# A change to a kernel

A Trainium2 kernel in Tile. Each change is traced through the code before it is run; then its result is given, and at the end why.

## The inputs

From the reference program:

~~~python
D_MODEL = 1024
BATCH = 1
SEQ = 512
DEPTH = 2
GRID_W = 64
CTX_LEN = 256
HEAD_DIM = 64
D_FF = 4 * D_MODEL
NORM_EPS = 1e-6
ROPE_BASE = 10000.0
NEG_INF = -1e30
GROUP_W = D_MODEL // 4
D_MIX = 4 * GROUP_W
NA_HEADS = GROUP_W // HEAD_DIM
WIN_H = 8
WIN_W = 16
NA_QBLK_W = 16
NA_KSPAN_W = 32
SWA_HEADS = GROUP_W // HEAD_DIM
SWA_KV_HEADS = 2
SWA_WINDOW = 128
SWA_BLOCK = 128
MLA_HEADS = 4
MLA_Q_LORA = 256
MLA_KV_LORA = 128
MLA_NOPE = 64
MLA_ROPE = 32
MLA_V = GROUP_W // MLA_HEADS
MLA_BLOCK = 128
SSD_INNER = GROUP_W
SSD_HEAD_DIM = 64
SSD_HEADS = SSD_INNER // SSD_HEAD_DIM
SSD_GROUPS = 2
SSD_STATE = 128
SSD_CONV = 5
SSD_CHUNK = 128
SSD_CONV_CH = SSD_INNER + 2 * SSD_GROUPS * SSD_STATE
NA_IN = 3 * NA_HEADS * HEAD_DIM
SWA_IN = (SWA_HEADS + 2 * SWA_KV_HEADS) * HEAD_DIM
MLA_IN = MLA_Q_LORA + MLA_KV_LORA + MLA_ROPE
SSD_IN = SSD_INNER + SSD_CONV_CH + 2 * SSD_HEADS
N_IN = NA_IN + SWA_IN + MLA_IN + SSD_IN
kernel_name = "hybrid_parallel_groups_dit_block"
~~~

The reference program's inputs, by name, type and shape:

~~~text
x: float32 [1, 512, 1024]
c: float32 [1, 1024]
ctx: float32 [1, 256, 1024]
c_ctx: float32 [1024]
w_mod: float32 [2, 1024, 6144]
b_mod: float32 [2, 6144]
g_norm1: float32 [2, 1024]
w_in: float32 [2, 1024, 2728]
na_rpb: float32 [2, 4, 15, 31]
swa_sink: float32 [2, 4]
mla_g_q: float32 [2, 256]
mla_g_kv: float32 [2, 128]
mla_w_uq: float32 [2, 256, 384]
mla_w_ukv: float32 [2, 128, 512]
ssd_conv_w: float32 [2, 5, 768]
ssd_conv_b: float32 [2, 768]
ssd_dt_bias: float32 [2, 2, 4]
ssd_a_log: float32 [2, 2, 4]
ssd_d: float32 [2, 4]
ssd_g_norm: float32 [2, 256]
w_out: float32 [2, 1024, 1024]
g_norm2: float32 [2, 1024]
w_mlp1: float32 [2, 1024, 4096]
w_mlp2: float32 [2, 4096, 1024]
g_final: float32 [1024]
~~~

## The kernel

This version passes the check below. Parts that the changes do not touch are left out, as marked.

~~~python
from contextlib import ExitStack
import concourse.bass as bass
import concourse.tile as tile
from concourse import mybir
from concourse._compat import with_exitstack
F32 = mybir.dt.float32
F32R = mybir.dt.float32r
I32 = mybir.dt.int32
AF = mybir.ActivationFunctionType
ALU = mybir.AluOpType
AX = mybir.AxisListType
P = 128
KD = 8
SEQ = 512
CTX = 256
T = SEQ + CTX
DEPTH = 2
EPS = 1e-6
BIG = 1e30
GW = 64
GH = 8
IN_BLOCKS = (
    [("xbc", i, 1952 + 128 * i) for i in range(6)]
    + [("z", i, 1696 + 128 * i) for i in range(2)]
    + [("cq", i, 1280 + 128 * i) for i in range(2)]
    + [("ckv", 0, 1536)]
    + [("sq", i, 768 + 128 * i) for i in range(2)]
    + [("sk", 0, 1024)]
    + [("nq", i, 128 * i) for i in range(2)]
    + [("nk", i, 256 + 128 * i) for i in range(2)]
)
BLK = {(g, i): n for n, (g, i, _) in enumerate(IN_BLOCKS)}
NB = 424
VEC = {}
_at = 0
for _n, _w in (("b_mod", 48), ("g1", 8), ("g2", 8), ("gf", 8), ("g_q", 2), ("g_kv", 1), ("conv_b", 6),
               ("conv_w", 30), ("ssd_g", 2), ("d_skip", 2), ("sink", 4), ("a_log", 8), ("dt_bias", 8)):
    VEC[_n] = (_at, _at + _w)
    _at += _w
NVEC = _at
NU = 39
OS, OM, ON, OD = 0, 2, 4, 6
REUSE = 3
WARM = (0,)
FM = 4
FB = 1
NAHEAD = (2, 4)
PACE = (6, 4, 4)
CON = {}
_at = 0
for _n, _w in (("ident", 128), ("up", 128), ("lo", 128), ("perm_s", 128), ("perm_m", 128), ("band", 384),
               ("krc", 128), ("krs", 128), ("sel", 2)):
    CON[_n] = (_at, _at + _w)
    _at += _w
NCON = _at
@with_exitstack
def kernel_body(ctx: ExitStack, tc: tile.TileContext, D: dict, out: bass.AP, dbg=None):
    nc = tc.nc
    V = nc.vector
    A = nc.scalar
    G = nc.gpsimd
    PE = nc.tensor
    counter = [0]
    def nm(s):
        counter[0] += 1
        return f"{s}_{counter[0]}"
    cp = ctx.enter_context(tc.tile_pool(name="cp", bufs=1))
    wp = ctx.enter_context(tc.tile_pool(name="wp", bufs=3))
    up = ctx.enter_context(tc.tile_pool(name="up", bufs=NU))
    kp = ctx.enter_context(tc.tile_pool(name="kp", bufs=1))
    sp = ctx.enter_context(tc.tile_pool(name="sp", bufs=2))
    ps_s = ctx.enter_context(tc.tile_pool(name="ps_s", bufs=2, space=bass.MemoryType.PSUM))
    ps_t = ctx.enter_context(tc.tile_pool(name="ps_t", bufs=4, space=bass.MemoryType.PSUM))
    def unit(tag, name, dtype=F32):
        if tag == "u":
            return up.tile([P, T], dtype, tag="u", name=name)
        return kp.tile([P, 776], dtype, tag=tag, name=name, bufs={"pr": 4, "pT": 3, "q": 3}[tag])
    def pss():
        return ps_s.tile([P, 1024], F32, tag="s", name=nm("pS"))
    def pst():
        return ps_t.tile([P, 512], F32, tag="t", name=nm("pt"))
    con = cp.tile([P, NCON], F32, tag="con", name="con")
    G.dma_start(con, D["con"])
    cv = {k: con[:, a:b] for k, (a, b) in CON.items()}
    ident = cv["ident"]
    ones = cp.tile([P, P], F32, tag="ones", name="ones")
    V.memset(ones, 1.0)
    zeros = cp.tile([P, 256], F32, tag="zeros", name="zeros")
    V.memset(zeros, 0.0)
    vecs = []
    for l in range(DEPTH):
        t = cp.tile([P, NVEC], F32, tag=f"vec{l}", name=f"vec{l}")
        G.dma_start(t, D["vec"][l])
        vecs.append({k: t[:, a:b] for k, (a, b) in VEC.items()})
        vecs[l]["conv"] = t[:, VEC["conv_b"][0]:VEC["conv_w"][1]]
    craw = cp.tile([P, KD, 2], F32, tag="craw", name="craw")
    nc.sync.dma_start(craw, D["cT"])
    cact = cp.tile([P, KD, 32], F32, tag="cact", name="cact")
    V.memset(cact, 0.0)
    cth = cp.tile([P, KD, 2], F32, tag="cth", name="cth")
    A.activation(cth, craw, AF.Tanh, scale=0.5)
    V.tensor_scalar(craw, craw, 0.5, None, ALU.mult)
    V.scalar_tensor_tensor(cact[:, :, 0:2], cth, 1.0, craw, ALU.add, ALU.mult)
    mods = [cp.tile([P, 48, 2], F32, tag=f"mod{l}", name=f"mod{l}") for l in range(DEPTH)]
    gsc = [cp.tile([P, 2, KD, 2], F32, tag=f"gsc{l}", name=f"gsc{l}") for l in range(DEPTH)]
    def mod_steps(l):
        steps = []
        for grp in range(1 if l == 0 else 0, 3):
            box = {}
            for k in range(KD):
                def step(grp=grp, k=k, box=box):
                    if k == 0:
                        box["ps"] = pst()
                    ws = []
                    for hf in range(2):
                        w = wp.tile([P, 1024], F32, tag="wr", name=nm("wm"))
                        c0 = grp * 2048 + hf * 1024
                        nc.sync.dma_start(w, D["w_mod"][l, k * P:(k + 1) * P, c0:c0 + 1024])
                        ws.append(w)
                    for g in range(4):
                        PE.matmul(box["ps"][32 * g:32 * g + 32, :], cact[:, k, :],
                                  ws[g // 2][:, (g % 2) * 512:(g % 2) * 512 + 512],
                                  start=k == 0, stop=k == KD - 1)
                    if k == KD - 1:
                        m = unit("q", nm("msb"))
                        A.copy(m[:, 0:512], box["ps"])
                        pt = pst()
                        for t in range(4):
                            PE.transpose(pt[:, t * P:(t + 1) * P], m[:, t * P:(t + 1) * P], ident)
                        dst = mods[l][:, grp * 16:(grp + 1) * 16, :].rearrange("p (g t) r -> p t g r", t=4)
                        src = pt.rearrange("p (t g c) -> p t g c", t=4, c=32)[:, :, :, 0:2]
                        V.tensor_copy(dst, src)
                        mv = mods[l][:, grp * 16:(grp + 1) * 16, :]
                        b = vecs[l]["b_mod"][:, grp * 16:(grp + 1) * 16]
                        V.tensor_tensor(mv, mv, b[:, :, None].to_broadcast([P, 16, 2]), ALU.add)
                        if grp == 0:
                            V.tensor_scalar(gsc[l][:, 0], mods[l][:, 8:16, :], 1.0, None, ALU.add)
                            V.tensor_tensor(gsc[l][:, 0], gsc[l][:, 0],
                                            vecs[l]["g1"][:, :, None].to_broadcast([P, KD, 2]), ALU.mult)
                        if grp == 2:
                            V.tensor_scalar(gsc[l][:, 1], mods[l][:, 32:40, :], 1.0, None, ALU.add)
                            V.tensor_tensor(gsc[l][:, 1], gsc[l][:, 1],
                                            vecs[l]["g2"][:, :, None].to_broadcast([P, KD, 2]), ALU.mult)
                steps.append(step)
        return steps
    def split_w(raw, shape, pool, th, tl, bufs=None):
        kw = {"bufs": bufs} if bufs else {}
        wh = pool.tile(shape, F32R, tag=th, name=nm(th), **kw)
        wl = pool.tile(shape, F32R, tag=tl, name=nm(tl), **kw)
        A.copy(wh, raw)
        V.tensor_tensor(wl, raw, wh.bitcast(F32), ALU.subtract)
        return wh, wl
    def load_w(src, nk):
        raw = wp.tile([P, nk, P], F32, tag="wr", name=nm("wr"))
        nc.sync.dma_start(raw, src)
        return split_w(raw, [P, nk, P], wp, "wh", "wl")
    def segs_of(full):
        return [(0, 0, SEQ), (1, SEQ, CTX)] if full else [(0, 0, SEQ)]
    def dense(src, acts, segs, evac, ks=range(KD), w=None):
        k0, nk = min(ks), max(ks) - min(ks) + 1
        wh, wl = w or load_w(src[:, k0:k0 + nk, :], nk)
        for s, c0, n in segs:
            ps = pst()
            mm = [(wh, 0, k) for k in ks] + [(wl, 0, k) for k in ks] + [(wh, 1, k) for k in ks]
            for i, (w, a, k) in enumerate(mm):
                PE.matmul(ps[:, :n], w[:, k - k0, :], acts[k][a][:, c0:c0 + n],
                          start=i == 0, stop=i == len(mm) - 1)
            evac(s, c0, n, ps[:, :n])
        return wh, wl
    def merge(*gens):
        gens = [[g, 0, n] for g, n in gens]
        while gens:
            g = min(gens, key=lambda x: (x[1] + 0.5) / x[2])
            try:
                next(g[0])
                g[1] += 1
            except StopIteration:
                gens.remove(g)
    def rsqrt_small(y, ss, n, tag):
        u = sp.tile([P, n], F32, tag=tag + "u", name=nm("rsu"))
        V.tensor_scalar(y.bitcast(I32), ss.bitcast(I32), -0.5, 1597463007.0, ALU.mult, ALU.add)
        for _ in range(3):
            V.tensor_tensor(u, y, y, ALU.mult)
            V.scalar_tensor_tensor(u, u, -0.5, ss, ALU.mult, ALU.mult)
            V.scalar_tensor_tensor(y, u, 1.5, y, ALU.add, ALU.mult)
    def rstd_col(sq, width, n_feat):
        nt = width // P
        pst_ = pst()
        for t in range(nt):
            PE.matmul(pst_[:, t:t + 1], sq[:, t * P:(t + 1) * P], ones[:, 0:1], start=True, stop=True)
        ss = sp.tile([P, nt], F32, tag=f"ss{nt}", name=nm("ss"))
        V.tensor_scalar(ss, pst_[:, :nt], 1.0 / n_feat, EPS, ALU.mult, ALU.add)
        rs = sp.tile([P, nt], F32, tag=f"rs{nt}", name=nm("rs"))
        rsqrt_small(rs, ss, nt, f"r{nt}")
        return rs
    def bcast(rs, width):
        nt = width // P
        pb = pss() if width > 512 else pst()
        for t in range(nt):
            PE.matmul(pb[:, t * P:(t + 1) * P], rs[:, t:t + 1].to_broadcast([P, P]), ident, start=True, stop=True)
        return pb
    def rstd_bcast(sq, width, n_feat):
        return bcast(rstd_col(sq, width, n_feat), width)
    def norm_seg(h, c0, n, order, acts, gs=None, shift=None, r=0, final=None):
        cs = slice(c0, c0 + n)
        acc = None
        for d in order:
            q = unit("q", nm("sq"))
            A.activation(q[:, :n], h[d][:, cs], AF.Square)
            if acc is None:
                acc = q
            else:
                G.tensor_tensor(acc[:, :n], acc[:, :n], q[:, :n], ALU.add)
            yield
        rs = rstd_col(acc, n, 1024)
        yield
        pb = bcast(rs, n)
        yield
        if final is not None:
            for d in order:
                final(d, cs, pb[:, :n])
                yield
            return
        if not acts:
            acts.extend((unit("u", nm("ah"), F32R), unit("u", nm("al"), F32R)) for _ in range(KD))
        for d in range(KD):
            t = unit("pr", nm("xn"))
            V.scalar_tensor_tensor(t[:, :n], h[d][:, cs], gs[:, d, r:r + 1], pb[:, :n], ALU.mult, ALU.mult)
            A.activation(acts[d][0][:, cs], t[:, :n], AF.Identity, bias=shift[:, d, r:r + 1])
            V.scalar_tensor_tensor(acts[d][1][:, cs], t[:, :n], shift[:, d, r:r + 1],
                                   acts[d][0][:, cs].bitcast(F32), ALU.add, ALU.subtract)
            yield
    def split_o(o, W):
        ah = unit("u", nm("oh"), F32R)
        al = unit("u", nm("ol"), F32R)
        A.copy(ah[:, :W], o[:, :W])
        V.tensor_tensor(al[:, :W], o[:, :W], ah[:, :W].bitcast(F32), ALU.subtract)
        return ah, al
    def dump(name, a):
        if dbg is not None and name in dbg:
            nc.sync.dma_start(dbg[name], a)
    turn = [0.0, 0.7]
    def evac(dst, src):
        turn[0] += turn[1]
        if turn[0] >= 1.0:
            turn[0] -= 1.0
            A.copy(dst, src)
        else:
            V.tensor_copy(dst, src)
    anchors = []
    LAG = 3
    def behind(fn, lag=LAG):
        if len(anchors) >= lag:
            with tc.issue_after(anchors[-lag]):
                fn()
        else:
            fn()
    def attend(q, k, parts, sinks, vt, put, sgn=-1.0):
        tabs = any(t is not None for _, _, t in parts)
        nkt = sum(n for _, n, _ in parts) // P
        probs = []
        m2 = sp.tile([P, 2], F32, tag="m2", name=nm("m2"), bufs=4)
        s2 = sp.tile([P, 2], F32, tag="s2", name=nm("s2"), bufs=4)
        at, off = [], 0
        for k0, n, tab in parts:
            at.append((0 if off == 0 else 512, off, n, tab))
            off += n
        pss2 = [pss(), pss()]
        mms = [(base + c, k0 + c, min(512, n - c)) for (base, _, n, _), (k0, _, _) in zip(at, parts)
               for c in range(0, n, 512)]
        for to, k0, w in mms:
            for a in range(2):
                PE.matmul(pss2[a][:, to:to + w], q[a], k[a][:, k0:k0 + w], start=True, stop=True)
        for a in range(2):
            ps, pr = pss2[a], unit("pr", nm("pr"))
            mcol = m2[:, a:a + 1]
            if tabs:
                first = BIG if sinks is None else sinks[a]
                for i, (base, o0, n, tab) in enumerate(reversed(at)):
                    V.tensor_tensor_reduce(pr[:, o0:o0 + n], ps[:, base:base + n],
                                           zeros[:, :n] if tab is None else tab[a], -sgn,
                                           first if i == 0 else m2x, ALU.add, ALU.min,
                                           mcol if i == len(at) - 1 else (m2x := sp.tile([P, 1], F32, tag="m2x", name=nm("mx"), bufs=4)))
                src = pr[:, :off]
            else:
                if sgn < 0:
                    V.tensor_reduce(mcol, ps[:, :off], AX.X, ALU.min)
                else:
                    V.tensor_reduce(mcol, ps[:, :off], AX.X, ALU.max, negate=True)
                if sinks is not None:
                    V.tensor_tensor(mcol, mcol, sinks[a], ALU.min)
                src = ps[:, :off]
            A.activation(pr[:, :off], src, AF.Exp, scale=-1.0 if tabs else sgn, bias=mcol, accum_out=s2[:, a:a + 1])
            if sinks is not None:
                e1 = sp.tile([P, 1], F32, tag="e1", name=nm("e1"), bufs=4)
                A.activation(e1, sinks[a], AF.Exp, scale=-1.0, bias=mcol)
                V.tensor_tensor(s2[:, a:a + 1], s2[:, a:a + 1], e1, ALU.add)
            V.reciprocal(s2[:, a:a + 1], s2[:, a:a + 1])
            A.activation(pr[:, :off], pr[:, :off], AF.Copy, scale=s2[:, a:a + 1])
            probs.append(pr)
        pts = []
        for a in range(2):
            pT = unit("pT", nm("pT"))
            for g0 in range(0, nkt, 4):
                n = min(4, nkt - g0)
                pt = pst()
                for i in range(n):
                    PE.transpose(pt[:, i * P:(i + 1) * P], probs[a][:, (g0 + i) * P:(g0 + i + 1) * P], ident)
                evac(pT[:, g0 * P:(g0 + n) * P], pt[:, :n * P])
            pts.append(pT)
        pv = pst()
        for t in range(nkt):
            for a in range(2):
                last_mm = PE.matmul(pv[64 * a:64 * a + 64, :P], vt(a, t), pts[a][:, t * P:(t + 1) * P],
                                    start=t == 0, stop=t == nkt - 1)
        anchors.append(last_mm.ins)
        put(pv[:, :P])
    dp = ctx.enter_context(tc.tile_pool(name="dp", bufs=1, space=bass.MemoryType.DRAM))
    h = []
    HQ = (nc.sync, nc.scalar)
    for d in range(KD):
        t = unit("u", nm("h"))
        HQ[d % len(HQ)].dma_start(t, D["hT"][d * P:(d + 1) * P, :])
        h.append(t)
    todo = mod_steps(0)
    def more(n=1):
        for _ in range(n):
            if todo:
                todo.pop(0)()
    hold_src = [D["hT"][d * P:(d + 1) * P, :] for d in range(KD)]
    acts = []
    def warm(n):
        ps = pst()
        for _ in range(n):
            PE.matmul(ps[:, 0:256], ones, zeros, start=True, stop=True)
    def first_mod(d):
        ps = pst()
        for k in range(KD):
            if k % 3 == 0:
                w = unit("u", nm("wm"))
                nk = min(3, KD - k)
                nc.sync.dma_start(w[:, :nk * 256], D["w_mod0"][d, :, k:k + nk, :].rearrange("p k c -> p (k c)"))
            g = k % 4
            PE.matmul(ps[32 * g:32 * g + 32, 0:256], cact[:, k, :], w[:, (k % 3) * 256:(k % 3) * 256 + 256],
                      start=k < 4, stop=k >= 4)
        m = sp.tile([P, 256], F32, tag="msb", name=nm("msb"), bufs=1)
        A.copy(m, ps[:, 0:256])
        pt = pst()
        for i in range(2):
            PE.matmul(pt[:, 2 * i:2 * i + 2], m[:, i * P:(i + 1) * P], cv["sel"], start=True, stop=True)
        mv = mods[0][:, 0:16, :].rearrange("p (i d) r -> p i d r", i=2)[:, :, d, :]
        b = vecs[0]["b_mod"][:, 0:16].rearrange("p (i d) -> p i d", i=2)[:, :, d]
        V.tensor_tensor(mv, pt[:, 0:4].rearrange("p (i r) -> p i r", i=2), b[:, :, None].to_broadcast([P, 2, 2]),
                        ALU.add)
        V.tensor_scalar(gsc[0][:, 0, d, :], mods[0][:, 8 + d, :], 1.0, vecs[0]["g1"][:, d:d + 1], ALU.add, ALU.mult)
    def first_norm():
        pbs = unit("u", nm("pbs"))
        acc = None
        warm(WARM[0])
        for d in range(KD):
            q = unit("q", nm("sq"))
            A.activation(q[:, :T], h[d], AF.Square)
            if acc is None:
                acc = q
            else:
                V.tensor_tensor(acc[:, :T], acc[:, :T], q[:, :T], ALU.add)
        rs = rstd_col(acc, T, 1024)
        first_mod(0)
        pb = bcast(rs, T)
        for d in range(1, FM):
            first_mod(d)
        A.copy(pbs[:, 0:SEQ], pb[:, 0:SEQ])
        V.tensor_copy(pbs[:, SEQ:T], pb[:, SEQ:T])
        acts.extend((unit("u", nm("ah"), F32R), unit("u", nm("al"), F32R)) for _ in range(KD))
        yield
        gs, shift = gsc[0][:, 0], mods[0][:, 0:8, :]
        for d in range(KD):
            if FB and d + FM < KD:
                first_mod(d + FM)
            for s, c0, n in segs_of(True):
                cs = slice(c0, c0 + n)
                t = unit("pr", nm("xn"))
                V.scalar_tensor_tensor(t[:, :n], h[d][:, cs], gs[:, d, s:s + 1], pbs[:, cs], ALU.mult, ALU.mult)
                A.activation(acts[d][0][:, cs], t[:, :n], AF.Identity, bias=shift[:, d, s:s + 1])
                V.scalar_tensor_tensor(acts[d][1][:, cs], t[:, :n], shift[:, d, s:s + 1],
                                       acts[d][0][:, cs].bitcast(F32), ALU.add, ALU.subtract)
            if not FB and d + FM < KD:
                first_mod(d + FM)
            yield
    rest = first_norm()
    order = ExitStack()
    order.enter_context(tc.manual_schedule(engines={nc.sync.engine}))
    next(rest)
    def transition(block, norm, parts):
        w, before = {}, iter(())
        for pi, part in enumerate(parts):
            order = range(KD) if pi % 2 == 0 else range(KD - 1, -1, -1)
            now = norm(*part, order)
            for i, d in enumerate(order):
                w[d] = block(d, part, w[d] if pi and i < REUSE else None)
                for _ in range((0, 1, 0, 1, 1, 1, 2, 2)[i]):
                    next(before, None)
                if i:
                    next(now)
            for _ in before:
                pass
            next(now)
            before = now
        return before
    for l in range(DEPTH):
        last = l == DEPTH - 1
        vec = vecs[l]
        full = segs_of(True)
        segs = segs_of(not last)
        parts = [(0, 0, 256), (0, 256, 256)] if last else full
        fine = parts if last else [(0, 0, 256), (0, 256, 256), (1, SEQ, CTX)]
        WS = sum(n for _, _, n in segs)
        mod = mods[l]
        oacts = {}
        blocks = {}
        vs = []
        dk = kp.tile([P, 6, 40], F32, tag="dk", name=nm("dk"), bufs=1)
        def vtok(t, c0, n):
            return vs[t // 2][:, (t % 2) * 384 + c0:(t % 2) * 384 + c0 + n]
        two = [pss(), pss()]
        acc = [two[i // 2][:, (i % 2) * 512:(i % 2) * 512 + NB] for i in range(4)]
        slabs = []
        def slab(pc, tiles):
            for kk in range(2):
                k = 2 * pc + kk
                for t in tiles:
                    for x, (a, w) in enumerate(((0, 0), (0, 1), (1, 0))):
                        PE.matmul(acc[t], acts[k][a][:, t * P:(t + 1) * P], slabs[pc][w][:, kk, :],
                                  start=k == 0 and x == 0, stop=k == KD - 1 and x == 2)
        late = 2 if l else 0
        for pc in range(4):
            raw = wp.tile([P, 2, NB], F32, tag="wr", name=nm("br"))
            nc.sync.dma_start(raw, D["w_b"][l, pc])
            slabs.append(split_w(raw, [P, 2, NB], wp, "wh", "wl"))
            for _ in range(PACE[2] if l else 2):
                next(rest, None)
            slab(pc, range(4))
            if pc == late:
                for _ in rest if l else ():
                    pass
                acc.extend(pst()[:, :NB] for _ in range(2))
            if pc >= late:
                slab(pc - late, (4, 5))
        for pc in range(4 - late, 4):
            slab(pc, (4, 5))
        order.close()
        vs.extend(unit("u", nm("vs")) for _ in range(3))
        for t in range(6):
            evac(vtok(t, 0, 384), acc[t][:, 0:384])
            evac(dk[:, t, :], acc[t][:, 384:424])
        vscr = dp.tile([SEQ, 256], F32, tag=f"vscr{l}", name=nm("vscr"))
        for t in range(4):
            G.dma_start(vscr[t * P:(t + 1) * P, :], vtok(t, 0, 256))
        def in_proj(g, i, sg, fn):
            dense(D["w_a"][l, BLK[g, i]], acts, sg, fn)
            more()
        def copy_to(tile_, scale=None, permute=False):
            def fn(s, c0, n, ps):
                dst = tile_[:, c0:c0 + n]
                src = ps
                if permute and s == 0:
                    dst = tile_[:, 0:SEQ].rearrange("p (c r) -> p r c", r=GH)
                    src = ps.rearrange("p (r c) -> p r c", c=GW)
                if scale is None:
                    evac(dst, src)
                else:
                    A.activation(dst, src, AF.Copy, scale=scale)
            return fn
        def proj(g, i):
            blocks[g, i] = unit("u", nm(g))
            in_proj(g, i, segs if g in ("cq", "sq", "nq") else full,
                    copy_to(blocks[g, i], scale={"sq": -0.125, "nq": 0.125}.get(g), permute=g in ("nq", "nk")))
        def small(name):
            return kp.tile([P, 6, 8], F32, tag=name, name=nm(name))
        v0, ab, dt, dta = small("v0"), small("ab"), small("dt"), small("dta")
        w0, w1 = small("w0"), small("w1")
        cumJ, tot, cd, wdt = small("cumJ"), small("tot"), small("cd"), small("wdt")
        def time_steps():
            bias = vec["dt_bias"][:, None, :].to_broadcast([P, 6, 8])
            V.tensor_tensor(v0, dk[:, :, 0:8], bias, ALU.add)
            V.scalar_tensor_tensor(ab, v0, -1.0, v0, ALU.mult, ALU.max)
            A.activation(ab, ab, AF.Exp, scale=-1.0)
            V.tensor_scalar(w0, ab, 2.0, None, ALU.add)
            V.reciprocal(w0, w0)
            V.tensor_tensor(ab, ab, w0, ALU.mult)
            V.tensor_tensor(w0, ab, ab, ALU.mult)
            V.tensor_scalar(w1, w0, 1.0 / 17, None, ALU.mult)
            for c in (15, 13, 11, 9, 7, 5, 3):
                V.scalar_tensor_tensor(w1, w1, 1.0 / c, w0, ALU.add, ALU.mult)
            V.scalar_tensor_tensor(w1, w1, 1.0, ab, ALU.add, ALU.mult)
            V.tensor_scalar(v0, v0, 0.0, None, ALU.max)
            V.scalar_tensor_tensor(dt, w1, 2.0, v0, ALU.mult, ALU.add)
            ea = sp.tile([P, 8], F32, tag="ea", name=nm("ea"))
            A.activation(ea, vec["a_log"], AF.Exp)
            V.scalar_tensor_tensor(dta, dt, -1.0, ea[:, None, :].to_broadcast([P, 6, 8]), ALU.mult, ALU.mult)
            pc = pst()
            for di, tri in enumerate((cv["up"], cv["lo"])):
                PE.matmul(pc[:, 24 * di:24 * di + 24], tri, dta[:, :, 4 * di:4 * di + 4], start=True, stop=True)
            PE.matmul(pc[:, 48:96], ones, dta, start=True, stop=True)
            for di in range(2):
                V.tensor_copy(cumJ[:, :, 4 * di:4 * di + 4], pc[:, 24 * di:24 * di + 24].rearrange("p (t e) -> p t e", e=4))
            V.tensor_copy(tot, pc[:, 48:96].rearrange("p (t e) -> p t e", e=8))
            A.activation(cd, tot, AF.Exp)
            V.tensor_tensor(wdt, tot, cumJ, ALU.subtract)
            A.activation(wdt, wdt, AF.Exp)
            V.tensor_tensor(wdt, wdt, dt, ALU.mult)
        xbcT = {}
        hconv = sp.tile([P, 36], F32, tag="hconv", name=nm("hconv"))
        V.tensor_scalar(hconv, vec["conv"], 0.5, None, ALU.mult)
        def conv(i):
            sg = full if i < 4 else segs
            W = sum(n for _, _, n in sg)
            raw = unit("q", nm("raw"))
            for c0, n in ((0, 2), (514, 4), (774, 2)):
                G.memset(raw[:, c0:c0 + n], 0.0)
            def put(s, c0, n, ps):
                evac(raw[:, 2 + 4 * s + c0:2 + 4 * s + c0 + n], ps)
            in_proj("xbc", i, sg, put)
            wc = hconv[:, 6:36].rearrange("p (k i) -> p k i", i=6)[:, :, i]
            n = W + 4 * (len(sg) - 1)
            acc = unit("q", nm("acc"))
            A.activation(acc[:, :n], raw[:, 0:n], AF.Identity, scale=wc[:, 0:1], bias=hconv[:, i:i + 1])
            for kk in range(1, 5):
                V.scalar_tensor_tensor(acc[:, :n], raw[:, kk:kk + n], wc[:, kk:kk + 1], acc[:, :n],
                                       ALU.mult, ALU.add)
            A.activation(raw[:, :n], acc[:, :n], AF.Tanh)
            xt_ = unit("u", nm("xbcT"))
            for s, c0, m in sg:
                V.scalar_tensor_tensor(xt_[:, c0:c0 + m], raw[:, c0 + 4 * s:c0 + 4 * s + m], 1.0,
                                       acc[:, c0 + 4 * s:c0 + 4 * s + m], ALU.add, ALU.mult)
            xbcT[i] = xt_
        zs = {}
        def gate_z(i):
            z = unit("u", nm("z"))
            th = unit("q", nm("zt"))
            def put(s, c0, n, ps):
                A.activation(th[:, c0:c0 + n], ps, AF.Tanh, scale=0.5)
                A.activation(z[:, c0:c0 + n], ps, AF.Copy, scale=0.5)
            in_proj("z", i, segs, put)
            V.scalar_tensor_tensor(z[:, :WS], th[:, :WS], 1.0, z[:, :WS], ALU.add, ALU.mult)
            zs[i] = z
        def ssd():
            order_f, order_b = (4, 5, 0, 1, 2, 3), (5, 4, 3, 2, 1, 0)
            xtok, S = {}, {}
            xu = [unit("u", nm("xtok")) for _ in range(2)]
            box = []
            def piece():
                if not box:
                    su = unit("u", nm("st"))
                    box.extend(su[:, 256 * i:256 * i + 256] for i in range(3))
                return box.pop(0)
            def st(t, g, di, e):
                return S[t, g][:, (2 * di + e) * 64:(2 * di + e) * 64 + 64]
            for t in order_f:
                cs = slice(t * P, (t + 1) * P)
                pt = pst()
                for i in range(4):
                    PE.transpose(pt[:, i * P:(i + 1) * P], xbcT[i][:, cs], ident)
                xk = xu[t // 3][:, (t % 3) * 256:(t % 3) * 256 + 256]
                bk = kp.tile([P, 256], F32, tag="btok", name=nm("btok"), bufs=2)
                A.copy(xk, pt[:, 0:256])
                V.tensor_copy(bk, pt[:, 256:512])
                xw = kp.tile([P, 2, 2, 2, 64], F32, tag="xw", name=nm("xw"))
                for di in range(2):
                    V.tensor_tensor(xw[:, :, di], xk.rearrange("p (g e f) -> p g e f", g=2, e=2),
                                    wdt[:, t, 4 * di:4 * di + 4].rearrange("p (g e) -> p g e", g=2)[:, :, :, None]
                                    .to_broadcast([P, 2, 2, 64]), ALU.mult)
                pn = pst()
                for g in range(2):
                    PE.matmul(pn[:, g * 256:(g + 1) * 256], bk[:, g * P:(g + 1) * P],
                              xw[:, g].rearrange("p d e f -> p (d e f)"), start=True, stop=True)
                xtok[t] = xk
                for g in range(2):
                    S[t, g] = piece()
                    evac(S[t, g], pn[:, g * 256:(g + 1) * 256])
                yield
            for di, order in enumerate((order_f, order_b)):
                for a, b in zip(order[:-1], order[1:-1]):
                    for g in range(2):
                        for e in range(2):
                            dh = 4 * di + 2 * g + e
                            V.scalar_tensor_tensor(st(b, g, di, e), st(a, g, di, e), cd[:, b, dh:dh + 1],
                                                   st(b, g, di, e), ALU.mult, ALU.add)
            before = [dict(zip(order_f[1:], order_f[:-1])), dict(zip(order_b[1:], order_b[:-1]))]
            yield
            ys = [unit("u", nm("y")) for _ in range(2)]
            for t in range(WS // P):
                cs = slice(t * P, (t + 1) * P)
                for g in range(2):
                    pc = pss()
                    BT, CT = xbcT[2 + g], xbcT[4 + g]
                    for di in range(2):
                        for e in range(2):
                            dh = 4 * di + 2 * g + e
                            x = 2 * di + e
                            PE.matmul(pc[:, x * P:(x + 1) * P], dta[:, t, dh:dh + 1].to_broadcast([P, P]),
                                      cv["lo"] if di else cv["up"], start=True, stop=True)
                    PE.matmul(pc[:, 512:640], BT[:, cs], CT[:, cs], start=True, stop=True)
                    ec = unit("q", nm("ec"))[:, 0:512].rearrange("p (x i) -> p x i", x=4)
                    A.activation(ec.rearrange("p x i -> p (x i)"), pc[:, 0:512], AF.Exp)
                    ee = unit("q", nm("ee"))[:, 0:512].rearrange("p (x i) -> p x i", x=4)
                    for di in range(2):
                        for e in range(2):
                            dh = 4 * di + 2 * g + e
                            x = 2 * di + e
                            A.activation(ee[:, x], pc[:, x * P:(x + 1) * P], AF.Relu, scale=-1.0,
                                         bias=cumJ[:, t, dh:dh + 1])
                    A.activation(ee, ee, AF.Exp, scale=-1.0)
                    cb = kp.tile([P, 2, P], F32, tag="cb", name=nm("cb"), bufs=2)
                    V.tensor_tensor(cb, con[:, CON["up"][0]:CON["lo"][1]].rearrange("p (d i) -> p d i", d=2),
                                    pc[:, None, 512:640].to_broadcast([P, 2, P]), ALU.mult)
                    wt = kp.tile([P, 2, P], F32, tag="wt", name=nm("wt"), bufs=2)
                    for di in range(2):
                        for e in range(2):
                            dh = 4 * di + 2 * g + e
                            V.scalar_tensor_tensor(ee[:, 2 * di + e], ee[:, 2 * di + e], dt[:, t, dh:dh + 1], cb[:, di],
                                                   ALU.mult, ALU.mult)
                    V.tensor_tensor(wt, ee[:, 0:2], ee[:, 2:4], ALU.add)
                    V.tensor_tensor(ec, ec, CT[:, None, cs].to_broadcast([P, 4, P]), ALU.mult)
                    py = pst()
                    for e in range(2):
                        hd = 2 * g + e
# ... lines 628 to 651 left out
        def mla():
# ... lines 653 to 659 left out
            G.dma_start(wkv[:, 0:512], D["w_ukv"][l])
            s2_ = unit("q", nm("s2"))
            A.activation(s2_[:, :T], ckv, AF.Square)
            rk = rstd_col(s2_, T, 128)
# ... lines 664 to 680 left out
            krr = kp.tile([P, 6, 32], F32, tag="krr", name=nm("krr"))
            tk = kp.tile([P, 4, 32], F32, tag="tk", name=nm("tk"))
# ... lines 683 to 692 left out
            vm = [unit("u", nm("vm")) for _ in range(2)]
            pk = pss()
            for t in range(6):
                PE.transpose(pk[0:32, t * P:(t + 1) * P], krr[:, t, :], ident)
# ... lines 697 to 699 left out
            for b in range(2):
                for s, c0, n in full:
                    ps = pst()
                    PE.matmul(ps[:, :n], wkv[:, b * P:(b + 1) * P], ckv[:, c0:c0 + n], start=True, stop=True)
                    for e in range(2):
                        evac(kh[2 * b + e][0:64, c0:c0 + n], ps[64 * e:64 * e + 64, :n])
            yield
            for t in range(6):
                ps = pst()
                PE.matmul(ps[:, :256], ckv[:, t * P:(t + 1) * P], wkv[:, 256:512], start=True, stop=True)
                evac(vm[t // 3][:, (t % 3) * 256:(t % 3) * 256 + 256], ps[:, :256])
            yield
            msc = -(96.0 ** -0.5)
            for b in range(3):
                for s, c0, n in segs:
                    ps = pst()
                    for k in range(2):
                        PE.matmul(ps[:, :n], wq[:, k * 384 + b * P:k * 384 + (b + 1) * P], cq[k][:, c0:c0 + n],
# ... lines 718 to 724 left out
                    else:
                        qr, qs = unit("q", nm("qr")), unit("q", nm("qs"))
                        A.activation(qr[:, :SEQ], ps, AF.Copy, scale=msc)
                        pp = pst()
                        PE.matmul(pp, cv["perm_m"], qr[:, :SEQ], start=True, stop=True)
                        V.tensor_tensor(qs[:, :SEQ], pp, sin[:, :SEQ], ALU.mult)
# ... lines 731 to 740 left out
                    def vt(a, t, b=b, j=j):
                        t, hd = t if j < 4 else 4 + t, 2 * b + a
                        return vm[t // 3][:, (t % 3) * 256 + hd * 64:(t % 3) * 256 + hd * 64 + 64]
# ... lines 744 to 748 left out
        def swa_rope():
# ... lines 750 to 752 left out
            for key in (("sq", 0), ("sq", 1), ("sk", 0)):
                x = blocks[key]
                pp = pst()
                PE.matmul(pp, cv["perm_s"], x[:, :SEQ], start=True, stop=True)
                t = unit("q", nm("rt"))
# ... lines 758 to 761 left out
        def swa():
            nsink = sp.tile([P, 4], F32, tag="nsink", name=nm("nsink"))
# ... lines 764 to 777 left out
                    def vt(a, t, tiles=tiles):
                        return vtok(tiles[t], 256 + 64 * a, 64)
# ... lines 780 to 787 left out
        def vnap(j, c0, n):
            if not vnu:
                vnu.extend(unit("u", nm("vnap")) for _ in range(2))
                for i in range(4):
                    G.dma_start(vnap(i, 0, 256), vscr.rearrange("(r j c) f -> j c r f", r=8, j=4)[i])
            return vnu[j // 2][:, (j % 2) * 256 + c0:(j % 2) * 256 + c0 + n]
        tabs = {}
        def na_tables(b):
            for i, (c0, n) in enumerate(((0, 768), (768, 512), (1280, 512))):
                tt = unit("u", nm("tab"))
                nc.sync.dma_start(tt[:, :n], D["na_tab"][l, b, :, c0:c0 + n])
                tabs[b, i] = tt[:, :n].rearrange("p (a k) -> p a k", a=2)
                yield
# ... lines 801 to 813 left out
                    def vt(a, t, b=b, tiles=tiles):
                        c0 = (2 * b + a) * 64
                        return vnap(tiles[t], c0, 64) if tiles[t] < 4 else vtok(tiles[t], c0, 64)
                    def put(ps, on=on, j=j, cs=cs):
                        if j < 4:
                            dst = on[:, 0:SEQ].rearrange("p (r c) -> p c r", c=GW)[:, 16 * j:16 * j + 16, :]
                            evac(dst, ps.rearrange("p (c r) -> p c r", r=GH))
                        else:
                            evac(on[:, cs], ps)
# ... lines 823 to 827 left out
        def calls(*fns):
            for f in fns:
                behind(f)
                yield
        KA, KB = (0, 1, 2, 3), (4, 5, 6, 7)
        h = [None] * KD
        hold = hold_src
        def out_block(d, part, s, c0, n, ks, w=None):
            if h[d] is None:
                h[d] = unit("u", nm("h"))
            src = h[d][:, c0:c0 + n]
            if part == 0:
                old = unit("pT", nm("old"))
                nc.sync.dma_start(old[:, :n], hold[d][:, c0:c0 + n])
                src = old[:, :n]
            def add(s, c0, n, ps):
                V.scalar_tensor_tensor(h[d][:, c0:c0 + n], ps, mod[:, 16 + d, s:s + 1], src, ALU.mult, ALU.add)
            return dense(D["w_out"][l, d], oacts, [(s, c0, n)], add, ks, w)
        def pj(*keys):
            return [lambda k=k: proj(*k) for k in keys]
# ... lines 848 to 873 left out
        def norm2(s, c0, n, order):
            return norm_seg(h, c0, n, order, nacts, gsc[l][:, 1], mod[:, 24:32, :], s)
        rest = transition(lambda d, p, w: out_block(d, 1, *p, KB, w), norm2, fine)
        if not last:
            todo = mod_steps(l + 1)
            hscr = dp.tile([KD * P, SEQ], F32, tag="hscr", name=nm("hscr"))
            hold_src = [hscr[d * P:(d + 1) * P, :] for d in range(KD)]
        def up_block(qd, f, sg, out=None, w=None):
            hh, hl = out or (unit("u", nm("hh"), F32R), unit("pT" if f == KD - 1 else "u", nm("hl"), F32R))
            def act(s, c0, n, ps):
                r, r2 = unit("q", nm("r")), unit("pr", nm("r2"))
                A.activation(r[:, :n], ps, AF.Relu)
                A.activation(hh[:, c0:c0 + n], r[:, :n], AF.Square)
                V.tensor_tensor(r2[:, :n], r[:, :n], r[:, :n], ALU.mult)
                V.tensor_tensor(hl[:, c0:c0 + n], r2[:, :n], hh[:, c0:c0 + n].bitcast(F32), ALU.subtract)
            w = dense(D["w_mlp1"][l, qd * KD + f], nacts, sg, act, w=w)
            return (hh, hl), w
        def down_block(qd, d, hid, sg, w=None):
            def add(s, c0, n, ps):
                V.scalar_tensor_tensor(h[d][:, c0:c0 + n], ps, mod[:, 40 + d, s:s + 1], h[d][:, c0:c0 + n],
                                       ALU.mult, ALU.add)
            w = dense(D["w_mlp2"][l, qd, d], hid, sg, add, w=w)
            if qd == 3 and not last and sg[0][0] == 0:
                cs = slice(sg[0][1], sg[0][1] + sg[0][2])
                nc.scalar.dma_start(hold_src[d][:, cs], h[d][:, cs])
            return w
# ... lines 900 to 920 left out
            def final(d, cs, pb):
                o = unit("q", nm("fin"))
                n = cs.stop - cs.start
                V.scalar_tensor_tensor(o[:, :n], h[d][:, cs], vec["gf"][:, d:d + 1], pb, ALU.mult, ALU.mult)
                nc.sync.dma_start(out[d * P:(d + 1) * P, cs], o[:, :n])
            def norm1(s, c0, n, order):
                return norm_seg(h, c0, n, order, None, final=final)
        else:
            def norm1(s, c0, n, order):
                return norm_seg(h, c0, n, order, acts, gsc[l + 1][:, 0], mods[l + 1][:, 0:8, :], s)
# ... lines 931 to 933 left out
def _layout(inp):
# ... lines 935 to 938 left out
    D = {}
    D["hT"] = c_(np.concatenate([g["x"][0].T, g["ctx"][0].T], axis=1))
    cc = np.stack([g["c"][0], g["c_ctx"]], axis=1)
    D["cT"] = c_(cc.reshape(KD, P, 2).transpose(1, 0, 2))
# ... lines 943 to 952 left out
    bc = np.concatenate([np.arange(512, 768), np.arange(1152, 1280), np.arange(2720, 2728), np.arange(1664, 1696)])
    wb = w_in[:, :, bc].reshape(DEPTH, 4, 2, P, NB)
    D["w_b"] = c_(wb.transpose(0, 1, 3, 2, 4))
    uq = np.concatenate([np.arange(96 * h, 96 * h + 64) for h in range(4)] +
# ... lines 957 to 968 left out
    def put(l, name, a):
        lo, hi = VEC[name]
        vec[l, :, lo:hi] = a
# ... lines 972 to 987 left out
    def cput(name, a):
        lo, hi = CON[name]
        con[:, lo:hi] = a
# ... lines 991 to 1001 left out
    def rope(dim):
        nf = dim // 4
        inv = (1.0 / (f(10000.0) ** (np.arange(nf, dtype=f) / f(nf)))).astype(f)
        tok = np.arange(SEQ)
        pos = np.stack([(tok // GW).astype(f), (tok % GW).astype(f)])
        d = np.arange(dim)
        half, w = d // (dim // 2), d % (dim // 2)
        ang = pos[half].astype(f) * inv[w % nf][:, None]
        return np.cos(ang).astype(f), (np.sin(ang) * np.where(w < nf, -1, 1)[:, None]).astype(f)
    c, s = rope(64)
    D["rope_s"] = c_(np.stack([np.tile(c, (2, 1)), np.tile(s, (2, 1))], axis=1))
    c, s = rope(32)
    D["rope_m"] = c_(np.stack([np.tile(c, (4, 1)), np.tile(s, (4, 1))], axis=1))
# ... lines 1015 to 1029 left out
def kernel(**inputs):
# ... lines 1031 to 1036 left out
    D = {k: nc.dram_tensor(f"in_{k}_dram", a.shape, F32, kind="ExternalInput").ap() for k, a in arrays.items()}
    out = nc.dram_tensor("out_0_dram", (1024, SEQ), F32, kind="ExternalOutput").ap()
# ... lines 1039 to 1043 left out
~~~

## The check

Each version is built for the chip and then run in the instruction-level simulator with its race detector on. The run must end, and the outputs must be finite and agree with the reference within bounds. A version can fail by a data race, a semaphore race, a deadlock, NaN or inf, wrong values, a read of memory that it has not written, or a refusal by the build. The simulator fills memory that was never written with NaN and refuses most reads of bytes that still belong to an earlier tile. Tile gives a tile its slot at its first write; tiles of one tag take their slots in the order in which the code first writes them, while other ready work may be reordered; a deadlock over slots is found when the kernel is built.

## Change 1, to the kernel above

~~~diff
--- before.py
+++ after.py
@@ -69,8 +69,8 @@
     up = ctx.enter_context(tc.tile_pool(name="up", bufs=NU))
     kp = ctx.enter_context(tc.tile_pool(name="kp", bufs=1))
     sp = ctx.enter_context(tc.tile_pool(name="sp", bufs=2))
-    ps_s = ctx.enter_context(tc.tile_pool(name="ps_s", bufs=2, space=bass.MemoryType.PSUM))
-    ps_t = ctx.enter_context(tc.tile_pool(name="ps_t", bufs=4, space=bass.MemoryType.PSUM))
+    ps_s = ctx.enter_context(tc.tile_pool(name="ps_s", bufs=1, space=bass.MemoryType.PSUM))
+    ps_t = ctx.enter_context(tc.tile_pool(name="ps_t", bufs=2, space=bass.MemoryType.PSUM))
     def unit(tag, name, dtype=F32):
         if tag == "u":
             return up.tile([P, T], dtype, tag="u", name=name)
@@ -265,7 +265,11 @@
         for k0, n, tab in parts:
             at.append((0 if off == 0 else 512, off, n, tab))
             off += n
-        pss2 = [pss(), pss()]
+        if k[0].shape[0] == 64:
+            two = ps_s.tile([P, 2048], F32, tag="s2", name=nm("pS2"), bufs=1)
+            pss2 = [two[:, 0:1024], two[:, 1024:2048]]
+        else:
+            pss2 = [pss(), pss()]
         mms = [(base + c, k0 + c, min(512, n - c)) for (base, _, n, _), (k0, _, _) in zip(at, parts)
                for c in range(0, n, 512)]
         for to, k0, w in mms:
@@ -422,8 +426,8 @@
         dk = kp.tile([P, 6, 40], F32, tag="dk", name=nm("dk"), bufs=1)
         def vtok(t, c0, n):
             return vs[t // 2][:, (t % 2) * 384 + c0:(t % 2) * 384 + c0 + n]
-        two = [pss(), pss()]
-        acc = [two[i // 2][:, (i % 2) * 512:(i % 2) * 512 + NB] for i in range(4)]
+        two = [pss(), pst(), pst()]
+        acc = [two[0][:, :NB], two[0][:, 512:512 + NB], two[1][:, :NB], two[2][:, :NB]]
         slabs = []
         def slab(pc, tiles):
             for kk in range(2):
~~~

### Trace

1. The diff, hunk by hunk.
 - Pools: `ps_s` goes from `bufs=2` to `bufs=1`, and `ps_t` from `bufs=4` to `bufs=2`. Tag "s" is `[P, 1024]` F32 (2 banks a slot) and tag "t" is `[P, 512]` F32 (1 bank a slot).
 - `attend`: when `k[0].shape[0] == 64`, one tile of new tag "s2", `[P, 2048]` F32, `bufs=1`, is cut into two 1024-column views. Otherwise two `pss()` tiles are taken as before, now from one "s" slot.
 - Input projection of a layer: `two` becomes one `pss()` and two `pst()`. `acc[0]` and `acc[1]` lie in the "s" tile, `acc[2]` and `acc[3]` in one "t" tile each.

2. PSUM space. Tag "s" takes 1 × 4096 B, "s2" takes 1 × 8192 B, and "t" takes 2 × 2048 B. The sum is 16384 B per partition, which is 8 banks of 2 KiB. The Trainium skill's PSUM page gives exactly 8 banks per partition, so the pools fit with nothing left over.

3. Does any matmul now cross a bank? In `attend` each matmul writes at most 512 columns, starting at `base + c`, a multiple of 512. The second view starts at column 1024, a bank edge. In the projection, `two[0][:, 512:512 + NB]` starts at a bank edge and is 424 columns wide. Each accumulation group in these score and projection tiles has its own bank, so one group's `start` cannot clear another's bits. This closes.

4. The "s2" branch in `attend`: who writes each view before its reads? The loop `for a in range(2): PE.matmul(pss2[a][:, to:to + w], ...)` covers the columns that the later reads of `ps` take, at the same offsets as before. Only the backing tile differs. The callers' `k` arguments are in lines left out, so which callers take this branch is not settled here.

5. The other branch in `attend`: `pss2 = [pss(), pss()]` with one "s" slot. Does the second tile wait for ever? The first write of `pss2[1]` needs `pss2[0]` released. The accessors of `pss2[0]` are its own matmuls and then its reduce and `AF.Exp`. With two key chunks, the code order is a=0 chunk 0, a=1 chunk 0, a=0 chunk 1. The a=0 chunk 1 matmul needs no new slot and can be placed earlier, as other ready work. Neither `m2` nor `s2` makes the a=0 readers depend on a=1, and "pr" has 4 slots. No cycle follows; only the overlap is lost.

6. The projection at layer 0, where `late = 2 if l else 0` gives `late = 0`. Before slab 0, the two `next(rest, None)` calls run `first_mod(4)` and `first_mod(5)`, since `FB` is 1 and `FM` is 4. Each takes `ps = pst()` and then `pt = pst()`. These tiles are read by `A.copy(m, ps[:, 0:256])` and by the `V.tensor_tensor` into `mv`, and are then released. Two "t" slots are enough for that.

7. Trip pc = 0. `slab(0, range(4))` first writes `acc[0]` and `acc[1]` (the one "s" slot), then `acc[2]` and `acc[3]` (both "t" slots). The "s" tile of `bcast(rs, T)` was read into `pbs` earlier, so that slot comes free. Then `pc == late` holds, so `acc.extend(pst()[:, :NB] for _ in range(2))` runs, and `slab(0, (4, 5))` makes the first writes of `acc[4]` and `acc[5]`.

8. When do `acc[4]` and `acc[5]` get slots? Both "t" slots belong to `acc[2]` and `acc[3]`. These are released only after their last accessors: the matmuls at k = 7 (pc = 3, `stop=k == KD - 1`) and then `evac(vtok(t, 0, 384), ...)` and `evac(dk[:, t, :], ...)` for t = 2 and 3. So the question is whether `slab(3, range(4))` can run before `acc[4]` is first written.

9. First path to slab 3: its weights. `split_w(raw, [P, 2, NB], wp, "wh", "wl")` uses `wp`, with `bufs=3`. The slabs of pc = 0, 1 and 2 take the three "wh" slots; slab 3 needs slab 0 released. Slab 0's accessors include `slab(0, (4, 5))`, which writes `acc[4]` and `acc[5]`. Thus slab 3's "wh" waits on the `acc[4]`/`acc[5]` matmuls, which wait on `acc[2]`/`acc[3]`, which wait on slab 3. That is a closed ring.

10. Second path: the activations. In trip pc = 1 the `next(rest, None)` calls run `first_mod(6)` and `first_mod(7)`, whose `pst()` tiles come after `acc[4]` and `acc[5]` in tag order. `acts[6]` is made from `gs[:, 6, ...]` and `shift[:, 6, ...]`, which `first_mod(6)` writes. The slab pc = 3 reads `acts[6]` and `acts[7]`. So `acc[2]` cannot finish without `first_mod(6)`, which cannot pass `acc[4]` for a "t" slot. This is a second ring, independent of the weight slots.

11. Could reordering open it? Moving `slab(1, range(4))` and `slab(2, range(4))` ahead is possible and still stops at pc = 3. Tiles of one tag are first written in code order, so neither slab 3's "wh" nor `first_mod(6)`'s `ps` can overtake. With the old pools, `acc[0]` to `acc[3]` sat in two "s" slots and the four "t" slots held `acc[4]`, `acc[5]` and two spare, so neither ring existed.

12. Layer 1: `late = 2`. At pc = 2 `acc[4]` and `acc[5]` are taken, and `slab(0, (4, 5))` still precedes the release of slab 0 that slab 3 needs. The weight ring returns there too.

13. Weighing. The bank total is exactly 8, bank bounds are kept, and the single "s" slot in `attend` only serializes. The projection's four long-lived "t" tiles on two slots form a wait cycle in layer 0 on every schedule, before any value is compared. The forecast is a slot deadlock, found as the kernel is built.

Verdict before the run: it deadlocks (chance of passing: 3 in 100).

### Result

The version deadlocked.

~~~text
DeadlockException: Deadlock detected!
Tile pt_87_371 (needed by I-373, InstMatmult from kernel.py::437) is waiting for a slot of tag 't' of pool 'ps_t' (bufs=2); all of that tag's slots are held by pt_66_279, pt_67_280.
Tile wh_116_547 (needed by I-549, InstTensorCopy from kernel.py::150) is waiting for a slot of tag 'wh' of pool 'wp' (bufs=3); all of that tag's slots are held by wh_109_489, wh_69_283, wh_90_387.
Tile wm_145_698 (needed by I-699, InstDMACopy from kernel.py::118) is waiting for a slot of tag 'wr' of pool 'wp' (bufs=3); all of that tag's slots are held by br_115_545, wm_144_696, wr_138_637.
If the tiles on a line above must be live at the same time, raise bufs= for their tag or give some of them another tag.
  line 1043, in kernel: with _tile.TileContext(nc) as tc:
~~~

## Trying a fix

Steps 8 and 9 found this. `pt_87_371` is the first of `acc[4]`/`acc[5]`, while `pt_66_279` and `pt_67_280` are `acc[2]`/`acc[3]`; `wh_116_547` is slab 3's weight. The six accumulators must leave both `ps_t` slots free, so the idle "s2" tile takes four and the "s" tile two.

~~~diff
--- before.py
+++ after.py
@@ -427,6 +427,6 @@
         def vtok(t, c0, n):
             return vs[t // 2][:, (t % 2) * 384 + c0:(t % 2) * 384 + c0 + n]
-        two = [pss(), pst(), pst()]
-        acc = [two[0][:, :NB], two[0][:, 512:512 + NB], two[1][:, :NB], two[2][:, :NB]]
+        four = ps_s.tile([P, 2048], F32, tag="s2", name=nm("pS2"), bufs=1)
+        acc = [four[:, i * 512:i * 512 + NB] for i in range(4)]
         slabs = []
         def slab(pc, tiles):
@@ -448,5 +448,6 @@
                 for _ in rest if l else ():
                     pass
-                acc.extend(pst()[:, :NB] for _ in range(2))
+                pair = pss()
+                acc.extend(pair[:, c:c + NB] for c in (0, 512))
             if pc >= late:
                 slab(pc - late, (4, 5))
~~~

The six accumulators now fill six separate banks of "s2" and "s", and both "t" slots serve `first_mod` and the norm. The total stays at 8 banks. The `bcast(rs, T)` tile leaves "s" before `acc[4]` needs it. The risk is in code the first fault hid: `attend` with one "s" slot relies on reordering, and `mod_steps` holds one of two "t" slots across steps, with left-out lines unseen. A pass is likely. Chance of passing: 80 in 100.

The patched version passed the check.

The patched version, not run on a chip, passed: no accumulator takes a slot of tag "t", so neither the ring of step 9 nor the one of step 10 can form, and the patch removes the fault. "must leave both `ps_t` slots free" is too strong: in `first_mod`, `A.copy` reads `ps` before `pt` is written, so one free slot serves it. The patch keeps "s2" and both pool cuts, and gives up the projection's accumulators in "t". No run tested either of its two hunks alone.

## Why change 1 failed

The deciding rule is the check's: a tile takes its slot at its first write, and tiles of one tag are first written in code order. A slot comes free only after its tile's last access. Before the change, the accumulators that live through the whole projection never filled tag "t", so the first write of `acc[4]` did not wait on the last slab.

On a chip. The build stops while the instructions are being ordered, so no program exists and nothing reaches a chip.

The trace in hindsight. Steps 8 and 9 decided it and hold. The second path in step 10 also stands in the code: `first_mod(6)` takes a "t" tile after `acc[4]`, and slab 3 reads `acts[6]`. The message does not name it, and the patched version lacks it, with both "t" slots spare in the projection. The layer 1 ring in step 12 was not reached, because the build stopped earlier. Steps 4 and 5 rest partly on callers that are left out. The patched version keeps both branches of `attend` and passed, which agrees with step 5 if a left-out caller takes the branch with two `pss()` tiles on one "s" slot.

To carry over. When accumulators that live through a whole loop move to another PSUM tag, or that tag loses slots, count the tiles of that tag live at once. If they outnumber the slots, check whether the release of those that hold the slots needs work that itself waits, through a slot or an input, on a tile still without a slot. Here that work was a later weight slab, and on the second path the activations made after `first_mod(6)`.
